# A change to a kernel

A Trainium2 kernel in raw Bass. Each change is traced through the code before it is run; then its result is given, and at the end why.

## The inputs

From the reference program:

~~~python
D_MODEL = 1024
BATCH = 1
SEQ = 256
DEPTH = 2
HEAD_DIM = 64
MOBA_HEADS = D_MODEL // (2 * HEAD_DIM)
MOBA_BLOCK = 256
MOBA_TOPK = 3
NSA_HEADS = D_MODEL // (2 * HEAD_DIM)
NSA_KV_GROUPS = 2
NSA_HEADS_PER_GROUP = NSA_HEADS // NSA_KV_GROUPS
NSA_CMP_BLOCK = 32
NSA_CMP_STRIDE = 16
NSA_CMP_HIDDEN = 256
NSA_SLC_BLOCK = 64
NSA_TOPN = 16
NSA_WINDOW = 512
NSA_FORCE_SCORE = 1e6
FOX_HEADS = D_MODEL // HEAD_DIM
D_FF = 4 * D_MODEL
REL_BUCKETS = 32
REL_MAX_DISTANCE = 1024
QUERY_BLOCK = 128
SEQ_ALIGN = MOBA_BLOCK
RMS_EPS = 1e-5
NEG_INF = -1e30
MOBA_W = MOBA_HEADS * HEAD_DIM
NSA_W = NSA_HEADS * HEAD_DIM
NSA_KV_W = NSA_KV_GROUPS * HEAD_DIM
EVEN_SPLITS = (MOBA_W, MOBA_W, MOBA_W, NSA_W) + (NSA_KV_W,) * 6 + (3 * NSA_HEADS,)
EVEN_IN = sum(EVEN_SPLITS)
FOX_W = FOX_HEADS * HEAD_DIM
ODD_SPLITS = (FOX_W, FOX_W, FOX_W, FOX_HEADS)
ODD_IN = sum(ODD_SPLITS)
N_BIAS_HEADS = MOBA_HEADS + NSA_HEADS
DEPTH_2 = 1
ATTN_HEADS = 8
ATTN_QK_DIM = 32
Q_BLOCK = 128
def setup_inputs(seed=0):
    out = dict(first_inputs(seed))
    for name, value in second_inputs(seed + 1).items():
        if name != "x":
            out[name + "_2"] = value
    return out
def setup_inputs(seed=0):
    import zlib
    import numpy as np
    out = dict(_drawn_inputs(seed))
    spreads = {}
    factors = {'mix_norm': 3.726,
     'cmp_pos_k': 7.781,
     'lambda_q1_2': 8.0,
     'lambda_k1_2': 8.0,
     'lambda_q2_2': 3.782,
     'lambda_k2_2': 34.928,
     'attn_subln_g_2': 2.985,
     'conv_b_2': 3.722,
     'ffn2_post_g_2': 3.587}
    for name, (base, spread) in spreads.items():
        noise = np.random.default_rng([zlib.crc32(name.encode()), seed]).standard_normal(out[name].shape)
        drawn = base * np.exp(spread * noise) if base else spread * noise
        out[name] = __import__('jax').numpy.asarray(drawn.astype(out[name].dtype))
    for name, factor in factors.items():
        out[name] = (out[name] * factor).astype(out[name].dtype)
    return out
~~~

## The kernel

This version passes the check below. Parts that the changes do not touch are left out, as marked.

~~~python
from contextlib import ExitStack
import numpy as np
import concourse.bass as bass
from concourse import mybir
F32 = mybir.dt.float32
F32R = mybir.dt.float32r
BF16 = mybir.dt.bfloat16
ALU = mybir.AluOpType
ACT = mybir.ActivationFunctionType
AX = mybir.AxisListType.X
NEG = -1e30
D = 1024
KT = 8
T = 256
FF = 32
F2 = 22
RAWN = 3
HLN = 3
CH = 2048
MIXK = [0, 1, 2, 4, 5, 6, 7, 8, 9, 10, 11, 3]
BOUNDS = [1, 2, 3, 4, 5, 6, 7, 8, 9, 10, 11, 12, 13, 14, 15, 16, 21, 27, 35, 46, 59, 77, 99, 128, 166, 216]
def plan():
    chunks = []
    def cols(name, layer, ntiles, ks, per):
# ... lines 25 to 28 left out
        for i in range(0, len(pieces), per):
            chunks.append([p for q in pieces[i:i + per] for p in q])
    def toks(name, layer, c, w, ks, per):
        for i in range(0, len(ks), per):
            chunks.append([(name, layer, k * 128, c, w) for k in ks[i:i + per]])
# ... lines 34 to 38 left out
    first = chunks[0]
    chunks[0] = [p for k in range(8) for n in range(2) for p in first[2 * (8 * n + k):2 * (8 * n + k) + 2]]
# ... lines 41 to 45 left out
    for half in range(2):
        chunks.append([("even_w_in", 0, k * 128, c, w) for k in range(4 * half, 4 * half + 4)
# ... lines 48 to 50 left out
    for i in range(0, 64, 16):
        chunks.append(pieces[i:i + 16])
# ... lines 53 to 61 left out
    def ffn(p):
# ... lines 63 to 66 left out
        for i in range(0, len(pieces), 16):
            chunks.append(pieces[i:i + 16])
# ... lines 69 to 77 left out
    return chunks
# ... lines 79 to 131 left out
def vectors(inputs):
# ... lines 133 to 158 left out
    return np.ascontiguousarray(np.concatenate([parts[n] for n, _ in VECS], axis=1))
# ... lines 160 to 169 left out
    def wait(self, token):
        if token:
            self.wait_ge(*token)
# ... lines 173 to 178 left out
class Gemm:
    def __init__(self, name, kind, nt, nk, per, drain, kmajor=0, after=2, fixed=()):
        self.name, self.kind, self.nt, self.nk, self.per = name, kind, nt, nk, per
        self.drain, self.kmajor, self.after, self.fixed = drain, kmajor, after, fixed
        self.blocks, self.events = [], []
        self.bank, self.free, self.end, self.out = {}, {}, {}, {}
# ... lines 185 to 208 left out
        self.chunks = 1 + max((o[2] for o in order), default=-1)
    def pair(self, n):
        return 4 if self.drain == "pg" and n == 7 else n // 2 if self.kind == "cols" else 0
def gemms():
    return [
# ... lines 214 to 234 left out
        Gemm("mu", "cols", 12, 8, 16, "ev_dve", kmajor=4, after=6, fixed=(3, 4)), Gemm("mz", "cols", 8, 8, 16, "ev_dve"),
# ... lines 236 to 243 left out
        Gemm("gate2", "cols", 2 * F2, 8, 16, "ev_dve", kmajor=4, after=6, fixed=(3, 4)),
        Gemm("ffn2", "cols", 8, F2, 11, "pg"),
    ]
def count(products, S, after):
# ... lines 248 to 250 left out
    for G in products:
        if G.kind == "attention":
            G.free = dict(last)
            last.update(after[G.name])
            continue
        for p in range(G.pairs):
            b = G.fixed[p] if p < len(G.fixed) else RING[ring % len(RING)]
            ring += p >= len(G.fixed)
            G.bank[p], G.free[p] = b, last.get(b)
# ... lines 260 to 268 left out
        for i, (n, k, c, at) in enumerate(G.order):
            left_chunk[c], left_pair[pair(n)] = i, i
        seen = set()
        G.first = chunk
        for i, (n, k, c, at) in enumerate(G.order):
# ... lines 274 to 287 left out
        at = G.events.index(early[-1])
        late = G.events[at + 1:]
        G.events = [x for x in G.events[:at] if x not in early]
        G.events += [("after", max(i for kind, i in G.events if kind == "chunk"))] + early + late
        chunk += G.chunks
    ends.sort()
    return [e for _, e in ends]
def stream_no(c, at=0):
# ... lines 296 to 301 left out
def build(nc, wstream, cdram, vdram, xdram, scratch, out):
    chunks = plan()
    widths = [sum(p[4] for p in c) for c in chunks]
    starts = np.concatenate([[0], np.cumsum([128 * w for w in widths])]).tolist()
    ctx = ExitStack()
    with ctx:
        S = {n: ctx.enter_context(nc.semaphore("s_" + n)) for n in SEMS}
        products = gemms()
        G = {p.name: p for p in products}
# ... lines 311 to 315 left out
        assert len(end_of) == len(chunks)
# ... lines 317 to 330 left out
        WH = [place(f"wh{i}", CH, F32R) for i in range(HLN)]
        WL = [place(f"wl{i}", CH, F32R) for i in range(HLN)]
# ... lines 333 to 337 left out
        AH = place("ah", FF * T, F32R)
# ... lines 339 to 414 left out
        PS = [ctx.enter_context(nc.psum_tensor(f"ps{i}", [128, 512], F32)) for i in range(8)]
# ... lines 416 to 427 left out
        def tile(k):
            return slice(k * T, k * T + T)
# ... lines 430 to 441 left out
        def fetch_to(e, c):
            while e.fetched < min(c + 1, len(chunks)):
# ... lines 444 to 453 left out
        def hi_to(e, c):
            while e.split < min(c + 1, len(chunks)):
# ... lines 456 to 459 left out
                if i >= HLN:
                    e.wait_ge(S["gemm"], end_of[i - HLN])
                e.g.activation(WH[i % HLN][:, 0:w], RAW[i % RAWN][:, 0:w], ACT.Copy).then_inc(S["hi"], 1)
        def lo_to(e, c):
            while e.split < min(c + 1, len(chunks)):
                i = e.split
                e.split += 1
                w, q = widths[i], i % HLN
                e.wait_ge(S["hi"], stream_no(i, 15))
                e.g.tensor_tensor(WL[q][:, 0:w], RAW[i % RAWN][:, 0:w], f32(WH[q][:, 0:w]),
# ... lines 470 to 474 left out
        def act_gemm(e, p, after=None, drain=None):
# ... lines 476 to 483 left out
        def dve_gemm(e, p, behind, after=None, drain=None):
# ... lines 485 to 493 left out
        def pe_chunk(e, c, at=0):
            e.wait_ge(S["lo"], stream_no(c, at))
            return WH[c % HLN], WL[c % HLN]
        def pe_cols(e, p, ks, xh, xl, ready, after=None):
            special = p.kmajor or (2 if p.per in (p.nk, 2 * p.nk) else 0)
            done = 0
            for n, k, c, at, fresh, signals in p.blocks:
                b = p.bank[p.pair(n)]
                if k == 0:
                    e.wait(p.free[p.pair(n)])
                wh, wl = pe_chunk(e, c, at)
# ... lines 505 to 509 left out
                e.g.matmul(o, wh[:, sl], xh[:, cs], start=start, stop=False, skip_group_check=pair)
                e.g.matmul(o, wh[:, sl], xl[:, cs], start=False, stop=False, skip_group_check=pair)
# ... lines 512 to 517 left out
        def pe_toks(e, p, ready):
            w = p.nt
            for _, k, c, at, fresh, signals in p.blocks:
                wh, wl = pe_chunk(e, c, at)
                ready(e, k)
                rh, rl = wh[:, at * w:at * w + w], wl[:, at * w:at * w + w]
                for tb in range(2):
                    if k == 0:
                        e.wait(p.free[tb])
# ... lines 527 to 533 left out
        def pe_narrow(e, p, ready, after=None):
            w = p.nt
            o = PS[p.bank[0]][0:w, 0:T]
            e.wait(p.free[0])
            for _, k, c, at, fresh, signals in p.blocks:
                wh, wl = pe_chunk(e, c, at)
                ready(e, k)
                sl = slice(at * w, at * w + w)
                e.g.matmul(o, wh[:, sl], XH[:, tile(k)], start=k == 0, stop=False)
                e.g.matmul(o, wh[:, sl], XL[:, tile(k)], start=False, stop=False)
# ... lines 544 to 586 left out
        def pe_finish(n, free, toks=True):
            def f(e):
                for t in free:
# ... lines 590 to 731 left out
        def act_out(e, dst, src, pv, base):
            e.wait_ge(S["pv"], pv)
            e.g.activation(AH[:, tile(dst)], src, ACT.Copy).then_inc(S["oh"], 1)
        def dve_out(e, dst, src, base):
            e.wait_ge(S["oh"], base + 1)
            e.g.tensor_tensor(AL[:, tile(dst)], src, f32(AH[:, tile(dst)]), ALU.subtract).then_inc(S["ol"], 1)
# ... lines 738 to 750 left out
        def act_begin(e):
            e.g.preload_act_table_set("natural_log_exp_and_others")
            e.split = 2
            for k in range(KT):
                if k % 2 == 0:
                    s = quarters[k // 2]
                    e.wait_ge(S[f"q{k // 2}"], 16)
                    e.g.activation(WH[0][:, s], RAW[0][:, s], ACT.Copy).then_inc(S["hi"], 1)
# ... lines 759 to 762 left out
            for i, s in enumerate(halves):
                e.wait_ge(S[f"v{i}"], 16)
                e.g.activation(WH[1][:, s], RAW[1][:, s], ACT.Copy).then_inc(S["hi"], 1)
        def dve_begin(e):
            e.split = 2
            for k in range(KT):
                if k % 2 == 0:
                    s = quarters[k // 2]
                    e.wait_ge(S["hi"], k // 2 + 1)
                    e.g.tensor_tensor(WL[0][:, s], RAW[0][:, s], f32(WH[0][:, s]), ALU.subtract).then_inc(S["lo"], 1)
                dve_split(e, 0, k)
            for i, s in enumerate(halves):
                e.wait_ge(S["hi"], 5 + i)
                e.g.tensor_tensor(WL[1][:, s], RAW[1][:, s], f32(WH[1][:, s]), ALU.subtract).then_inc(S["lo"], 1)
# ... lines 777 to 999 left out
        def pe_even(e):
# ... lines 1001 to 1006 left out
            for i, name in enumerate(("cmpk", "cmpv")):
                p = G[name]
                o = PS[p.bank[0]][0:30, 0:256]
                e.wait(p.free[0])
                e.wait_ge(S["blkl"], i + 1)
                for _, mi, c, at, fresh, signals in p.blocks:
                    wh, wl = pe_chunk(e, c)
                    s = slice(i * 480 + mi * 30, i * 480 + mi * 30 + 30)
                    sl = slice(at * 256, at * 256 + 256)
                    e.g.matmul(o, e_blkh[:, s], wh[:, sl], start=mi == 0, stop=False)
                    e.g.matmul(o, e_blkl[:, s], wh[:, sl], start=False, stop=False)
# ... lines 1018 to 1023 left out
            e.wait(p.free[0])
# ... lines 1025 to 1032 left out
            e.wait(p.free[0])
# ... lines 1034 to 1040 left out
            e.wait(p.free[0])
# ... lines 1042 to 1050 left out
            for g in range(2):
                p = G[f"cs{g}"]
                o = PS[p.bank[0]]
                e.wait(p.free[0])
# ... lines 1055 to 1070 left out
            for i in range(A.n + 3):
                if i == 4:
                    e.wait(G["even"].free.get(2))
# ... lines 1074 to 1098 left out
                if 0 <= i - 2 < A.n:
                    if i - 2 < 2:
                        e.wait(G["even"].free.get(A.turn_bank(i - 2)))
# ... lines 1102 to 1104 left out
            pe_cols(e, G["eo"], range(8), AH, AL, o_ready(0))
# ... lines 1106 to 1109 left out
        def pe_even_pv(e, q):
            d = even_pair(q)
            b = even_bank(d)
            if d < 3:
                e.wait(G["even"].free.get(b))
# ... lines 1115 to 1141 left out
        def act_mlp(e, l):
            p, n = G[f"up{l}"], 1 + 2 * l
            def turn(pair):
                e.wait_ge(S["sqr"], a_no(l, pair))
                e.g.activation(AH[:, pair * 512:pair * 512 + 512], TF[pair % 4][:, :], ACT.Copy).then_inc(S["ah"], 1)
# ... lines 1147 to 1163 left out
        def dve_mlp(e, l):
            p, d, n = G[f"up{l}"], G[f"down{l}"], 1 + 2 * l
            def turn(pair):
                s = slice(pair * 512, pair * 512 + 512)
                e.wait_ge(S["ah"], a_no(l, pair))
                e.g.tensor_tensor(AL[:, s], TF[pair % 4][:, :], f32(AH[:, s]), ALU.subtract).then_inc(S["al"], 1)
# ... lines 1170 to 1187 left out
        def pe_mlp(e, l):
            free = [(S["ex"], 24 if l == 0 else 39)]
            def ready(e, k):
                e.wait_ge(S["al"], a_no(l, k // 2))
            pe_cols(e, G[f"up{l}"], range(8), XH, XL, x_ready(1 + 2 * l), after=pe_finish(1 + 2 * l, free, toks=False))
            pe_cols(e, G[f"down{l}"], range(FF), AH, AL, ready)
# ... lines 1194 to 1223 left out
        def pe_turn_narrow(e, p, src, at):
            o = PS[p.bank[0]]
            e.wait(p.free[0])
# ... lines 1227 to 1235 left out
        def dve_narrow(p, n):
            def drain(e, _):
# ... lines 1238 to 1297 left out
        def pe_odd(e):
# ... lines 1299 to 1311 left out
            for i in range(A.n + 3):
                if i < A.n:
                    pe_odd_scores(e, i)
                if 0 <= i - 2 < A.n:
                    if i - 2 < 2:
                        e.wait(G["odd"].free.get(A.turn_bank(i - 2)))
                    pe_turn(e, A, i - 2)
                if 0 <= i - 3 < A.n:
# ... lines 1320 to 1322 left out
                    if d < 3:
                        e.wait(G["odd"].free.get(b))
# ... lines 1325 to 1330 left out
            pe_cols(e, G["oo"], range(8), AH, AL, o_ready(8))
# ... lines 1332 to 1358 left out
        def act_ffn(e, f):
            p, n = G[f"gate{f}"], 4 if f == 1 else 6
            def turn(j):
                e.wait_ge(S["gp"], f_no(f, j))
                e.g.activation(AH[:, tile(j)], TF[j % 4][:, 0:T], ACT.Copy).then_inc(S["fah"], 1)
# ... lines 1364 to 1388 left out
        def dve_ffn(e, f):
            p, n = G[f"gate{f}"], 4 if f == 1 else 6
            def turn(j):
                e.wait_ge(S["fah"], f_no(f, j))
                e.g.tensor_tensor(AL[:, tile(j)], TF[j % 4][:, 0:T], f32(AH[:, tile(j)]), ALU.subtract).then_inc(S["fal"], 1)
# ... lines 1394 to 1430 left out
            if f == 1:
                lo_to(e, G["mu"].first + 1)
            dve_post(e, G[f"ffn{f}"], p_no(f), 0.5)
        def pe_ffn(e, f):
            n = 4 if f == 1 else 6
            free = [(S["r"], 4)] if f == 1 else [(S["pr"], 2)]
            def ready(e, k):
                e.wait_ge(S["fal"], f_no(f, k))
            pe_cols(e, G[f"gate{f}"], range(8), XH, XL, x_ready(n), after=pe_finish(n, free, toks=False))
            pe_cols(e, G[f"ffn{f}"], range(F2), AH, AL, ready)
# ... lines 1441 to 1446 left out
                    e.settle()
                    e.link(e.g.tensor_tensor(ACC[:, :], ACC[:, :], q[:, 0:T], ALU.add))
                    e.settle()
                    e.g.tensor_tensor(ACC[:, :], ACC[:, :], q[:, T:2 * T], ALU.add).then_inc(S["psb"], 1)
                    e.wait_ge(S["psb"], 3 * at + pair + 1)
                else:
                    e.g.tensor_tensor(ACC[:, :], q[:, 0:T], q[:, T:2 * T], ALU.add).then_inc(S["psb"], 1)
                    e.wait_ge(S["psb"], 3 * at + pair + 1)
            e.wait_ge(S["pss"], 2 * at + 1)
            e.g.tensor_tensor(ACC[:, :], ACC[:, :], SQ[:, 0:T], ALU.add).then_inc(S["psq"], 1)
            if at == 2:
                for k in range(1, KT, 2):
                    e.wait_ge(S["pg"], KT * at + k + 1)
                    e.g.tensor_tensor(H[:, tile(k)], H[:, tile(k)], Y[:, tile(k)], ALU.add).then_inc(S["pn_p"], 1)
        def post_token(at, k):
            if at == 2:
                return (S["pn_p"], k // 2 + 1) if k % 2 else (S["pn_v"], 2 * KT + k // 2 + 1)
            return S["pn_v"], KT * at + k + 1
        def act_post(e, p, at):
            def squares(e, pair):
                e.wait_ge(*p.end[pair])
                ps = PS[p.bank[pair]]
                if pair < 3:
                    if pair == 2:
                        e.wait_ge(S["psb"], 3 * at + 1)
                    e.g.activation(TMP[pair % 2][:, :], ps[:, :], ACT.Square).then_inc(S["psa"], 1)
                else:
                    x = slice(0, T) if pair == 3 else slice(T, 2 * T)
                    e.g.activation(SQ[:, x], ps[:, x], ACT.Square).then_inc(S["pss"], 1)
            act_gemm(e, p, drain=squares)
            e.wait_ge(S["pmm"], at + 1)
            rsqrt_sums(e, T, 1e-6, ln_no(at=at)).then_inc(S["py"], 1)
        def act_new_tiles(e, at, n):
            for k in range(KT):
                e.wait(post_token(at, k))
                act_split(e, n, k)
            for pair in range(4):
                s = slice(pair * 512, pair * 512 + 512)
                e.g.activation(Y[:, s], H[:, s], ACT.Square).then_inc(S["ysq"], 1)
        def dve_post(e, p, at, factor):
            a, b = RT[:, 0:T], RT[:, T + 2:2 * T + 2]
            gname = ("f1post", "mixpost", "f2post")[at]
            def scale(k):
                e.g.scalar_tensor_tensor(out=Y[:, tile(k)], in0=PS[p.bank[p.pair(k)]][:, T * (k % 2):T * (k % 2) + T],
                                         scalar=v_(gname, k, 1), in1=RB[:, 0:T], op0=ALU.mult,
                                         op1=ALU.mult).then_inc(S["pg"], 1)
            def add(k):
                e.wait_ge(S["pg"], KT * at + k + 1)
                e.g.tensor_tensor(H[:, tile(k)], H[:, tile(k)], Y[:, tile(k)], ALU.add).then_inc(S["pn_v"], 1)
            e.wait_ge(S["rl"], ln_no(at=at))
            e.link(e.g.tensor_scalar(a, PS[MISC][:, 0:T], 1e-6, None, ALU.add))
            e.wait_ge(S["py"], at + 1)
            rsqrt_dve(e, a, b, RB[:, 0:T], factor).then_inc(S["pr"], 1)
            e.wait_ge(S["pr"], at + 1)
            if at == 2:
                for k in range(0, KT, 2):
                    scale(k)
                    scale(k + 1)
                    add(k)
                return
            scale(0)
            add(0)
            scale(1)
            for k in range(1, KT):
                if k + 1 < KT:
                    scale(k + 1)
                add(k)
                dve_split(e, 5 + at, k - 1)
            dve_split(e, 5 + at, KT - 1)
            e.wait_ge(S["ysq"], 4 * at + 4)
            e.link(e.g.tensor_tensor(Y[:, 0:1024], Y[:, 0:1024], Y[:, 1024:2048], ALU.add))
            e.settle()
            e.link(e.g.tensor_tensor(Y[:, 0:512], Y[:, 0:512], Y[:, 512:1024], ALU.add))
            e.settle()
            e.g.tensor_tensor(ACC[:, :], Y[:, 0:256], Y[:, 256:512], ALU.add).then_inc(S["ysum"], 1)
        def pe_post(e, p, at, free):
            o = PS[MISC]
            for t in free:
                e.wait(t)
            e.wait_ge(S["psq"], at + 1)
# ... lines 1527 to 1532 stand in the diff
                e.wait(post_token(2, k))
                s = slice((k - 1) * T, (k + 1) * T)
                e.g.dma_start(out[:, s], H[:, s]).then_inc(S["d_out"], 16)
            e.wait_ge(S["d_out"], 64)
        MIX = Attention(40, 16, (3, 4), (5,), 40, every=2)
        OB, YB, NB, DB = 0, 1, 6, (7, 2)
        MIXED = [0, 4, 5, 6, 7, 1, 8, 2, 9, 10, 11, 3]
        def ssm_steps(i):
            return range(min(18, (5 * i + 3) // 4) if i else 0, min(18, (5 * i + 8) // 4))
        def late_steps(i):
            return ([("sub", s, i - 4 * s - 6) for s in range(4) if 1 <= i - 4 * s - 6 <= 4]
                    + [("grp", g, i - 7 * g - 7) for g in range(2) if 1 <= i - 7 * g - 7 <= 6])
        def nb_no(kind, i):
            return [("sub", 0), ("grp", 0), ("sub", 1), ("grp", 1), ("sub", 2), ("sub", 3)].index((kind, i)) + 1
        def mixed_no(t):
            return MIXED.index(t) + 1
        def sp_mixer(e):
            for name in ("mu", "mz", "mn", "mq", "mk", "mv", "mo"):
                sp_gemm(e, G[name])
        def act_mixer(e):
            def silu_u(pair):
                for f in (2 * pair, 2 * pair + 1):
                    e.wait_ge(S["cvd"], f + 1)
                    e.g.activation(uv[:, f, 3:259], TF[f % 4][:, 0:T], ACT.Silu).then_inc(S["cts"], 1)
            def drain_u(e, pair):
                if pair:
                    silu_u(pair - 1)
                e.wait(G["mu"].out[pair])
                e.wait_ge(S["zero"], 3)
                for f in (2 * pair, 2 * pair + 1):
                    e.g.activation(TF[f % 4][:, 0:T], uv[:, f, 0:T], ACT.Identity, scale=v_("convw", 4 * f, 1),
                                   bias=v_("convb", f, 1)).then_inc(S["cva"], 1)
            def drain_z(e, pair):
                if pair == 0:
                    silu_u(5)
                zs = m_zs[:, pair * 512:pair * 512 + 512]
                e.wait(G["mz"].out[pair])
                e.g.activation(zs, zs, ACT.Silu).then_inc(S["zs"], 1)
                if pair == 3:
                    e.g.preload_act_table_set("natural_log_exp_and_others")
            act_gemm(e, G["mu"], after=act_finish(5, 1e-6), drain=drain_u)
            act_gemm(e, G["mz"], drain=drain_z)
            act_gemm(e, G["mn"])
            act_gemm(e, G["mq"])
            softplus_act(e, DT, 32, 2)
            e.g.activation(SMALL[:, 160:176], v_("alog"), ACT.Exp).then_inc(S["ea"], 1)
            act_gemm(e, G["mk"])
            act_gemm(e, G["mv"], drain=act_toks(G["mv"], m_v, 0, 5))
            for g in range(2):
                p = G[f"cb{g}"]
                e.wait_ge(*p.end[0])
                e.g.activation(m_cbt[:, g * 384:g * 384 + 384], PS[p.bank[0]][:, 0:384], ACT.Copy).then_inc(S["ev_act"], 1)
            e.wait_ge(S["lam_d"], 1)
            e.g.activation(LAM[:, 0:2], LAM[:, 0:2], ACT.Exp).then_inc(S["lam_a"], 1)
            A = MIX
            for i in range(30):
                for h in ssm_steps(i):
                    if h < 16:
                        b, p = DB[h % 2], m_eb[h % 3]
                        e.wait_ge(S["sd"], h + 1)
                        e.wait_ge(S["na"], 1)
                        if h >= 3:
                            e.wait_ge(S["sy"], h - 3 + 1)
                        e.wait_ge(*G["mv"].end[1])
                        e.g.activation(p[:, 0:128], PS[b][:, 0:128], ACT.Exp, bias=NA[:, h:h + 1])
                        e.g.activation(p[:, 128:256], PS[b][:, 128:256], ACT.Exp, bias=DEC[:, h:h + 1])
                        e.g.activation(p[:, 256:384], PS[b][:, 256:384], ACT.Exp, bias=NA[:, 16 + h:17 + h]).then_inc(S["sx"], 1)
                if i < A.n:
                    act_exp(e, A, i)
                if 0 <= i - 2 < A.n and A.pv(i - 2) is not None:
                    act_turned(e, A, i - 2)
                q = i - 3
                if 0 <= q < A.n and q % 4 == 3:
                    e.wait_ge(S["pv"], A.pv(q) + 1)
                    e.g.activation(m_oa[:, tile(q // 4)], PS[OB][:, 0:256], ACT.Copy).then_inc(S["oa"], 1)
                for kind, s, step in late_steps(i):
                    if kind == "sub" and step == 2:
                        e.wait_ge(S["nb_a"], nb_no("sub", s))
                        rsqrt_act(e, RT[:, 0:T], RB2[:, :]).then_inc(S["nb_y"], 1)
                    elif kind == "sub" and step == 3:
                        e.wait_ge(S["om"], s + 1)
                        e.g.activation(AH[:, tile(s)], m_oa[:, tile(s)], ACT.Copy).then_inc(S["mh"], 1)
# ... lines 1615 to 1617 left out
                    elif kind == "grp" and step <= 5:
                        k = 4 * s + step - 2
                        e.wait_ge(S["yn"], k + 1)
                        e.g.activation(AH[:, tile(4 + k)], Y[:, tile(k)], ACT.Copy).then_inc(S["mh"], 1)
            act_post(e, G["mo"], 1)
            act_new_tiles(e, 1, 6)
        def pool_mixer(e):
            e.wait_ge(*G["ffn1"].end[4])
            e.g.memset(uv[:, :, 0:3], 0.0).then_inc(S["zero"], 1)
            for pair in range(6):
                for f in (2 * pair, 2 * pair + 1):
                    c, d = TF[f % 4][:, 0:T], TF[f % 4][:, T:2 * T]
                    e.wait(G["mu"].out[pair])
# ... lines 1631 to 1666 left out
        def dve_mixer(e):
# ... lines 1668 to 1678 left out
            def drain_u(e, pair):
                f0, p = 2 * pair, G["mu"]
# ... lines 1681 to 1690 left out
            dve_gemm(e, G["mu"], 1, after=dve_finish(5, 1e-6, then=scaled(32.0 ** -0.5)), drain=drain_u)
# ... lines 1692 to 1732 left out
            for i in range(30):
# ... lines 1734 to 1760 left out
                for kind, s, step in late_steps(i):
# ... lines 1762 to 1772 left out
                    elif kind == "sub" and step == 4:
                        e.wait_ge(S["mh"], mixed_no(s))
                        e.g.tensor_tensor(AL[:, tile(s)], m_oa[:, tile(s)], f32(AH[:, tile(s)]),
# ... lines 1776 to 1779 left out
                    elif kind == "grp":
# ... lines 1781 to 1790 left out
                        if step > 2:
                            t = 4 + k - 1
                            e.wait_ge(S["mh"], mixed_no(t))
                            e.g.tensor_tensor(AL[:, tile(t)], Y[:, tile(k - 1)], f32(AH[:, tile(t)]),
                                              ALU.subtract).then_inc(S["ml"], 1)
            dve_gemm(e, G["mo"], 1)
            lo_to(e, G["gate2"].first + 1)
            dve_post(e, G["mo"], 1, 1.0)
        def pe_mixer(e):
            pe_cols(e, G["mu"], range(8), XH, XL, x_ready(5), after=pe_finish(5, [(S["pr"], 1)]))
# ... lines 1801 to 1813 left out
            for x in range(4):
                tb, half, p = x // 2, x % 2, G[f"xt{x}"]
                e.wait(p.free[0])
# ... lines 1817 to 1821 left out
            for g in range(2):
# ... lines 1823 to 1825 left out
                e.wait(p.free[0])
# ... lines 1827 to 1829 left out
            for i in range(30):
                for h in ssm_steps(i):
# ... lines 1832 to 1834 left out
                    if 0 <= q < 16:
                        if q == 0:
                            e.wait(G["mixer"].free.get(YB))
# ... lines 1838 to 1845 left out
                if 0 <= i - 2 < A.n and A.pv(i - 2) is not None:
                    if i - 2 == 1:
                        e.wait(G["mixer"].free.get(5))
                    pe_turn(e, A, i - 2)
                q = i - 3
                if 0 <= q < A.n and A.pv(q) is not None:
                    h = q // 2
                    if h == 0:
                        e.wait(G["mixer"].free.get(OB))
# ... lines 1855 to 1860 left out
                for kind, s, step in late_steps(i):
# ... lines 1862 to 1870 left out
                    else:
                        e.wait(G["mixer"].free.get(NB))
# ... lines 1873 to 1876 left out
            pe_cols(e, G["mo"], MIXK, AH, AL, ready)
            pe_post(e, G["mo"], 1, [(S["sx"], 15)])
        def pe_decay(e, h):
            ps = PS[DB[h % 2]]
            if h < 2:
                e.wait_ge(S["na"], 1)
                e.wait(G["mixer"].free.get(DB[h]))
# ... lines 1884 to 1894 left out
        def pe_mixer_scores(e, i):
# ... lines 1896 to 1899 left out
            if i < 2:
                e.wait(G["mixer"].free.get(A.bank(i)))
# ... lines 1902 to 1910 left out
        def _(g):
# ... lines 1912 to 1922 left out
        def _(g):
# ... lines 1924 to 1933 left out
        def _(g):
# ... lines 1935 to 1944 left out
        def _(g):
# ... lines 1946 to 1955 left out
        def _(g):
# ... lines 1957 to 1978 left out
~~~

## The check

Each version is built for the chip and then run in the instruction-level simulator with its race detector on. The run must end, and the outputs must be finite and agree with the reference within bounds. A version can fail by a data race, a semaphore race, a deadlock, NaN or inf, wrong values, a read of memory that it has not written, or a refusal by the build. The simulator fills memory that was never written with NaN and refuses most reads of bytes that still belong to an earlier tile.

## Change 1, to the kernel above

~~~diff
--- before.py
+++ after.py
@@ -1527,6 +1527,14 @@
             e.g.matmul(o[:, 0:T], c_("ones1024"), ACC[:, :], start=True, stop=False)
             e.wait_ge(S["pss"], 2 * at + 2)
             e.g.matmul(o[:, 0:T], c_("ones1024"), SQ[:, T:2 * T], start=False, stop=True).then_inc(S["pmm"], 1)
+            if at < 2:
+                pe_idle(e, p, at)
+        def pe_idle(e, p, at):
+            c = p.first + p.chunks - 1
+            o = PS[3]
+            e.wait(G["mu" if at == 0 else "gate2"].free[0])
+            for i in range(36):
+                e.g.matmul(o[:, 0:T], WH[c % HLN][:, 0:128], AH[:, tile(i % 8)], start=True, stop=True)
         def sp_end(e):
             for k in range(1, KT, 2):
                 e.wait(post_token(2, k - 1))
~~~

### Trace

1. Hunk, first part: `pe_post` gains `if at < 2: pe_idle(e, p, at)` after the `pmm` increment, so after ffn1 (at=0) and mo (at=1). Second part: the new `pe_idle` waits on `free[0]` of mu or gate2, then issues 36 matmuls writing `PS[3][:, 0:256]`. They read `WH[c % HLN][:, 0:128]`, c being the last chunk of p, and `AH` tiles 0 to 7. No semaphore is incremented.

2. Are the operands legal? `WH` and `AH` are placed as F32R, both in SBUF. The stationary slice is 128 by 128, the moving slice 128 by 256, and the output is 256 fp32 words per partition, half of one 2 KiB bank. Each matmul starts and stops its own group. This closes on the declarations.

3. Does the output overwrite live PSUM? Both mu and gate2 have `fixed=(3, 4)`, so pair 0 is bank 3, and `G.free[p] = b, last.get(b)` has `free[0]` hold the last recorded release of bank 3. The real product performs the same wait at `if k == 0: e.wait(p.free[p.pair(n)])`. Its first write uses `start`, so it can replace the dummy values. Bank 3 closes if `last` covers its users; the body of `count` is partly left out.

4. Can that wait deadlock? If bank 3 held an ffn1 or mo pair, its release comes from `scale` incrementing `pg`. `scale` runs after `pr`, which needs `py` and `pmm`. PE increments `pmm` on the matmul issued before `pe_idle`, so no cycle appears. At at=1 the same chain applies with `pmm` at 2.

5. Were the reads written? For at=0, `act_ffn` writes `AH[:, tile(j)]`, and ffn1 consumes all 22 tiles after `e.wait_ge(S["fal"], ...)`, which covers 0 to 7. For at=1 tiles 0 to 11 come through `mh` and `ml` before mo. WH of the last chunk was consumed by p itself. Neither NaN nor unwritten memory follows.

6. Who may overwrite `WH[c % 3]` while the 36 reads run? Chunk c+3 shares its slot. `hi_to` guards that write only by `e.wait_ge(S["gemm"], end_of[i - HLN])`, that is `end_of[c]`. That value belongs to the genuine final use of chunk c in ffn1 or mo, before `pe_post`. The new matmuls increment nothing, so the guard is already met when they begin. With c mod 3 = 0, for example, chunks c+1 and c+2 take slots 1 and 2, and chunk c+3 takes slot 0 again.

7. Does another wait order ACT behind the dummies? ACT passes `pmm`, makes `py`, and waits on `post_token` for the new tiles. DVE's scale and add satisfy those tokens. None is a PE completion after `pe_idle`. The fetch and split chain is released by `lo`, `hi` and the old `gemm` count. Chunk c+4 would need `end_of[c+1]`, reached by real matmuls after the dummies, but chunk c+3 does not. Only an earlier-issued ACT wait on mu output or on its norm finish could protect c+3.

8. Where does ACT issue c+3? `dve_ffn` calls `lo_to(e, G["mu"].first + 1)`, so c+1 and c+2 are ready before the post-norm. The event list places `("after", max chunk)` before the early drains, but lines 274 to 287 and the body of `act_gemm` are left out. Whether c+3 lies before `act_finish` therefore cannot be read. A look-ahead of three slots would issue it there, leaving PE's read and ACT's write unordered. If c+3 comes after the finish, PE's finish result would order it.

9. What about AH? Mixed outputs rewrite tiles 0 to 11 only after later mixer products, and FFN 2 rewrites after gate2. Those are downstream of PE's later real matmuls. But `pool_mixer` waits only for `G["ffn1"].end[4]` before `memset(uv[:, :, 0:3], 0.0)`. That suggests `uv` may reuse FFN storage. Its placement is left out; overlap with AH tiles 0 to 7 would be a second unprotected reuse, since end[4] also precedes the dummies.

10. Does numerical output depend on the dummies? Their products are overwritten by the next start, and they change no operand. Even a raced read would not need to give a wrong final value, yet the detector rejects unordered accesses.

11. Forecast: the bank is guarded and operands exist, but the last-chunk WH read has outlived its `gemm` reuse permission. A data race between PE's dummy read and ACT's next split is the leading failure, with the Pool clear as another possible one. The hidden event order leaves substantial room for a pass.

Verdict before the run: it fails with a data race (chance of passing: 39 in 100).

### Result

The version failed with a data race.

~~~text
RaceCondition: Single-core race (core 0)
WRITE(wh1_53) without proper synchronization with prior op READ(wh1_53) which is PE instruction #6676, but this WRITE is only synchronized with PE instructions through #6640.
Prior Instruction I-12227 :  PE Matmult out=[dt.float32@ps3_set:[[512, 128], [1, 256]]] in=[dt.float32r@ah_61_set+768:[[8192, 128], [1, 256]], dt.float32r@wh1_53_set:[[2048, 128], [1, 128]]] start_tensor_calc=True stop_tensor_calc=True tile_size=(128, 128) tile_position=(0, 0) 
Current Instruction I-2428 : ACT Activation wait:S[s_w1]>=752 out=[dt.float32r@wh1_53_set:[[2048, 128], [1, 2048]]] in=[dt.float32@raw1_50_set:[[2048, 128], [1, 2048]], 0, 1, 0] func=ActivationFunctionType.Copy  update:S[s_hi]++1
~~~

## Trying a fix

Steps 6 and 7 found it: ACT's write of `wh1` waits only for `s_w1` at 752 and is ordered after PE #6640, but not after the read by dummy #6676. Reads without a release need storage never rewritten; resident `ones1024` also avoids step 9's `AH` exposure.

~~~diff
--- before.py
+++ after.py
@@ -1531,9 +1531,8 @@
                 pe_idle(e, p, at)
         def pe_idle(e, p, at):
-            c = p.first + p.chunks - 1
             o = PS[3]
             e.wait(G["mu" if at == 0 else "gate2"].free[0])
             for i in range(36):
-                e.g.matmul(o[:, 0:T], WH[c % HLN][:, 0:128], AH[:, tile(i % 8)], start=True, stop=True)
+                e.g.matmul(o[:, 0:128], c_("ones1024"), c_("ones1024"), start=True, stop=True)
         def sp_end(e):
             for k in range(1, KT, 2):
~~~

The 36 matmuls stay, at both sites, but read only a constant that `pe_post` uses before them and again at the last post-norm, so no slot reuse can race with them. One operand on both sides gives equal dtypes, and 128 output columns fit bank 3. Counts and space are unchanged. The remaining risks are a bank 3 release that is wrong in left-out code, or a restriction on the constant as moving operand; both look small. Chance of passing: 87 in 100.

The patched version passed the check.

The pass bears out the patch, though not on a chip. It cures the fault: the dummies leave `WH` and `AH`. Given up are half the moving columns. That `ones1024` is never rewritten rests on left-out lines: only its two uses in `pe_post` are printed besides the patch, and `c_` is left out. "waits only for `s_w1` at 752" is true only of the wait on the instruction itself: ACT has also waited on `gemm` earlier, for the count that `hi_to` requires. "need storage never rewritten" is too strong: storage that ACT rewrites would also do if ACT first waited for a count from the last dummy or from a later PE matmul.

## Why change 1 failed

The deciding rule comes from `hi_to`: a slot of `WH` may be refilled once `gemm` reaches `end_of[i - HLN]`, so every reader of the old chunk must precede that count, or another PE completion that ACT awaits before the write. Before the change the real products were PE's readers, and that count covered them. The dummies come after it, and no other wait put ACT's write behind them.

On a chip (not run) the output would likely survive. The raced read only feeds `PS[3]`, which the next product restarts, and ACT's written values do not depend on it.

The trace in hindsight. The forecast was right. Step 6 decided it: "The new matmuls increment nothing, so the guard is already met when they begin." Step 8 rested on left-out lines, namely where ACT issues chunk c+3 relative to the finish; the result settles that the write was not ordered behind the dummies. Step 6's "guards that write only by" is too strong: the message shows that the write also waits for `s_w1`, though that wait does not put it behind the dummies. Step 9's doubt about `uv` and `AH` was a guess over hidden placement, and it stays undecided: the patched version no longer reads `AH` in the dummies. Steps 3 and 4 also relied on unseen parts of `count`; the patched version keeps the same bank 3 wait and passes.

To carry over. When filler matmuls are added after a product, check that each buffer they read is never rewritten, or that its next writer is ordered behind the last of them, for example by a count signalled by that one or by a later matmul; the last chunk's old count does not cover a new reader, even one whose result is discarded.
